# A change to a kernel

A Trainium2 kernel in raw Bass. Each change is traced through the code before it is run; then its result is given, and at the end why.

## The inputs

From the reference program:

~~~python
D_MODEL = 2048
BATCH = 1
SEQ = 256
DEPTH = 1
MLA_HEADS = 8
QK_NOPE = 128
QK_ROPE = 64
V_HEAD = 128
Q_LORA = 512
KV_LORA = 512
ROPE_THETA = 10000.0
SWA_Q_HEADS = 16
SWA_KV_HEADS = 2
SWA_GROUP = SWA_Q_HEADS // SWA_KV_HEADS
SWA_HEAD_DIM = 64
WINDOW = 128
BLOCK = 128
REL_BUCKETS = 32
REL_MAX_DIST = 128
MLP_HIDDEN = 4 * D_MODEL
EPS = 1e-6
MLA_WIDTH = MLA_HEADS * V_HEAD
SWA_WIDTH = SWA_Q_HEADS * SWA_HEAD_DIM
MIX_WIDTH = MLA_WIDTH + SWA_WIDTH
SWA_KV_WIDTH = SWA_KV_HEADS * SWA_HEAD_DIM
IN_WIDTH = Q_LORA + KV_LORA + QK_ROPE + SWA_WIDTH + 2 * SWA_KV_WIDTH
IN_SPLIT_POINTS = (
    Q_LORA,
    Q_LORA + KV_LORA,
    Q_LORA + KV_LORA + QK_ROPE,
    Q_LORA + KV_LORA + QK_ROPE + SWA_WIDTH,
    Q_LORA + KV_LORA + QK_ROPE + SWA_WIDTH + SWA_KV_WIDTH,
)
N_MEM = 256
D_MIX = D_MODEL
D_DELTA = D_MIX // 2
D_CONV = D_MIX - D_DELTA
DN_HEADS = 8
DN_HEAD_DIM = D_DELTA // DN_HEADS
DN_CONV_W = 4
DN_CHUNK = 64
CF_CONV_W = 31
XA_HEADS = 4
def setup_inputs(seed=0):
    out = dict(first_inputs(seed))
    for name, value in second_inputs(seed + 1).items():
        if name != "x":
            out[name + "_2"] = value
    return out
def setup_inputs(seed=0):
    import zlib
    import numpy as np
    out = dict(_drawn_inputs(seed))
    spreads = {}
    factors = {'q_a_norm': 6.762,
     'kv_a_norm': 4.733,
     'sinks': 5.742,
     'norm_mix_g_2': 3.559,
     'dn_norm_g_2': 8.0,
     'cf_dw_b_2': 3.141,
     'cf_ln_g_2': 19.651,
     'cf_ln_b_2': 19.602,
     'norm_xa_g_2': 8.0,
     'norm_mem_g_2': 8.0,
     'norm_mlp_g_2': 12.626,
     'norm_final_g_2': 8.004}
    for name, (base, spread) in spreads.items():
        noise = np.random.default_rng([zlib.crc32(name.encode()), seed]).standard_normal(out[name].shape)
        drawn = base * np.exp(spread * noise) if base else spread * noise
        out[name] = __import__('jax').numpy.asarray(drawn.astype(out[name].dtype))
    for name, factor in factors.items():
        out[name] = (out[name] * factor).astype(out[name].dtype)
    return out
~~~

## The kernel

This version passes the check below. Parts that the changes do not touch are left out, as marked.

~~~python
from contextlib import ExitStack
import numpy as np
import concourse.bass as bass
from concourse import mybir
P = 128
F32 = mybir.dt.float32
F32R = mybir.dt.float32r
BF16 = mybir.dt.bfloat16
I32 = mybir.dt.int32
ALU = mybir.AluOpType
ACT = mybir.ActivationFunctionType
AX = mybir.AxisListType.X
ADD, SUB, MUL, MAX, MIN = ALU.add, ALU.subtract, ALU.mult, ALU.max, ALU.min
# ... lines 14 to 28 left out
def constants():
# ... lines 30 to 33 left out
    parts = [
# ... lines 35 to 38 left out
        ("le", (i <= j) * 1.0),
        ("gt", (i > j) * 1.0),
# ... lines 41 to 49 left out
    at, cols = 0, []
# ... lines 51 to 55 left out
class Waits:
    def __init__(self, engine):
        self.engine, self.passed = engine, {}
    def wait_ge(self, name, sem, value):
        if self.passed.get(name, 0) < value:
            self.passed[name] = value
            self.engine.wait_ge(sem, value)
# ... lines 63 to 68 left out
class Marks:
    def __init__(self, counted=None, sems=None):
        self.counted, self.sems = counted, sems
        self.count, self.value, self.emptied = {}, {}, {}
    def up(self, sig, *key, by=1, frees=None):
        n = self.count[sig] = self.count.get(sig, 0) + by
        self.value[(sig, *key)] = n
        for use in () if frees is None else frees if isinstance(frees, (list, tuple)) else (frees,):
            self.emptied.setdefault(use.n, {})[sig] = n
        return (self.sems and self.sems[sig]), by
    def note(self, sig, *key):
        self.value[(sig, *key)] = self.count[sig]
    def empties(self, use, sig):
        self.emptied.setdefault(use.n, {})[sig] = self.count[sig]
    def dma(self, sig, *key):
        return self.up(sig, *key, by=16)
    def at(self, sig, *key):
        if self.counted is None:
            return sig, None, 0
        return sig, self.sems[sig], self.counted.value[(sig, *key)]
# ... lines 89 to 96 left out
        self.bank, self.n, self.before = bank, n, before
# ... lines 98 to 108 left out
class Memory:
    def __init__(self, nc, A, out):
        base = -(-nc.sbuf_base // 64) * 64
        at = [base]
# ... lines 113 to 141 left out
        def arena(name, shape, off, dt=F32):
            return place(name, shape, dt, ar0 + off)[0]
# ... lines 144 to 157 left out
        self.PF = inht("PF", [P, 2 + 256], 29824)
        self.WARM = inht("WARM", [P, 384], 0)
        self.PC = arena("PC", [P, 2, 1024], 0)
        self.PS = arena("PS", [P, 2, 1344], 8192)
        self.BIAS = arena("BIAS", [P, 16, 2, P], 18944)
        self.CT = arena("CT", [P, 2, 8, 256], 35328, F32R)
        self.KD = arena("KD", [P, 2, 2, 2, 64], 51712)
        self.KRT = arena("KRT", [P, 256], 53760)
# ... lines 166 to 171 stand in the diff
        self.ND = inht("ND", [P, 2, P], 28800)
        self.Q = inht("Q", [P, 2, 1536], 0)
        self.KV = inht("KV", [P, 2, 2048], 12288)
        self.QST = inh("QST", [P, 8, 256], 0)
        self.KTD = inh("KTD", [P, 2, 256], 8192)
        self.PTS = [[inh(f"PTS0{i}", [P, 2, 3, P], 10240 + 3072 * i) for i in range(2)],
                    [arena("PTS10", [P, 2, 3, P], 68096), inht("PTS11", [P, 2, 3, P], 28672)]]
        self.S = arena("S", [P, 2, 2, 2, 2, P], 59904)
        self.HB = []
        for i, o in enumerate((0, 6144, 12288, 18432, 24576, 59904)):
# ... lines 182 to 230 left out
    def cst(self, name):
        a, b = CONST_COLS[name]
        return self.CST[:, a:b]
    def bank(self, use):
        return self.ps[use.bank][:, :]
# ... lines 236 to 247 left out
    def turned(self, nm, part, kt):
# ... lines 249 to 261 left out
    def proj(self, ci, tb, c0, w):
        return self.PC[:, tb, c0:c0 + w] if ci < 2 else self.PS[:, tb, c0 - 1024:c0 - 1024 + w]
# ... lines 264 to 298 left out
    def bank(self):
        i, before = self.empty.pop(0)
        self.uses += 1
        return Use(i, self.uses, before)
# ... lines 303 to 311 left out
        i, before = self.sums[gs][tb]
# ... lines 313 to 422 left out
def plan_all(A):
# ... lines 424 to 499 left out
    def gen_swa():
# ... lines 501 to 518 left out
        p.now("swa")
# ... lines 520 to 528 left out
        for hg in (par, par + 2):
# ... lines 530 to 564 left out
    def gen_mla(h):
        u = h % 6
        hq = (0, 0, 1, 1, 1, 2, 2, 2)[h]
        while (not p.had("swa") or not p.had("kv", h // 2) or not p.had("rope", hq)
# ... lines 569 to 609 left out
    p.until(("swa",))
# ... lines 611 to 620 left out
    def mlp(tag, norm, ev_last, by_block=None):
        def turn(u, e, ci):
# ... lines 623 to 630 left out
        def ev_up(e):
            def evict(ci, own, i):
# ... lines 633 to 635 left out
                p.bg.append(turn(u, e, ci))
# ... lines 637 to 914 left out
        for tb in range(2):
# ... lines 916 to 920 left out
def rows_sig(key, kt):
# ... lines 922 to 928 left out
    if key == "w_out":
        if kt < 8:
            return f"mla{kt % 6}.v", "y", kt
        return f"swa{(kt - 8) // 2 % 2}.v", "y", (kt - 8) // 2
# ... lines 933 to 959 left out
def tensor_program(pe, on, m, M, plan):
    up, at, freed = M.up, M.at, M.freed
    ident = m.cst("ident")
# ... lines 963 to 984 left out
    def half(x):
# ... lines 986 to 1002 left out
        M.note("gemm.t", "end", x.key)
# ... lines 1004 to 1017 left out
    def half_turned(x):
        XX = m.HT if x.key[:2] == "m1" else m.XT
        for n in range(4):
# ... lines 1021 to 1036 left out
            if n == 3:
                M.note("gemm.t", x.i)
        M.note("gemm.t", "end", x.key)
# ... lines 1040 to 1042 left out
        for tb in range(2):
# ... lines 1044 to 1072 left out
    def onehot_turn(k, b0, b1):
        on.wait_ge(*at("bias.v", "onehot", k))
        on.wait_ge(*at("prep.v", "idb"))
        for g2, b in enumerate((b0, b1)):
# ... lines 1077 to 1083 left out
            t.then_inc(*up("bias.t", "turn", k, g2))
    @named
    def bias(k, g2, b):
        bk = m.bank(b)
        on.wait_ge(*at("bias.a", "turned", k, g2))
# ... lines 1089 to 1102 left out
        for tb in range(2):
# ... lines 1104 to 1106 left out
    def swa_keys(b):
        bk = m.bank(b)
        on.wait_ge(*at("swa.v", "keys"))
# ... lines 1110 to 1115 left out
        t.then_inc(*up("swa.t", "keys"))
    @named
    def swa_queries(pr, b):
# ... lines 1119 to 1124 left out
        for i in range(2):
            for tb in range(2):
                c = 64 + 128 * (2 * pr + i)
                t = pe.transpose(bk[:, i * 256 + tb * P:i * 256 + (tb + 1) * P], m.PS[:, tb, c:c + 128], ident)
        t.then_inc(*up("swa.t", "queries", pr))
    @named
    def swa_scores(par, hg, odd, b0, b1):
        k0, k1 = m.bank(b0), m.bank(b1)
        g = hg // 2
        on.wait_ge(*at("swa.a", "keys"))
        for s in freed(b0) + freed(b1):
            on.wait_ge(*s)
        for i in range(2):
            pb, tile = odd * 64, 2 * hg + i
            on.wait_ge(*at("swa.a", "queries", tile // 2))
# ... lines 1140 to 1145 left out
        t.then_inc(*up(f"swa{par}.t", "scores", hg, odd))
    @named
    def swa_turn(par, hg, *bs):
        sb = m.S[:, par, :, :, :, :]
        on.wait_ge(*at(f"swa{par}.v", "divided", hg))
        for tb, b in enumerate(bs):
            for s in freed(b):
                on.wait_ge(*s)
            for i in range(4):
                t = pe.transpose(m.bank(b)[:, i * P:(i + 1) * P], sb[:, i % 2, i // 2, tb, :], ident)
            t.then_inc(*up(f"swa{par}.t", "turn", hg, tb))
# ... lines 1157 to 1162 stand in the diff
            on.wait_ge(*s)
# ... lines 1164 to 1173 stand in the diff
        st, bk = f"mla{h % 6}", m.bank(b0)
        for s in freed(b0):
            on.wait_ge(*s)
        for c in q_tile(h):
            on.wait_ge(*at("evq.a", c))
            on.wait_ge(*at("evq.v", c))
        for tb in range(2):
            pe.transpose(bk[:, tb * P:(tb + 1) * P], m.Q[:, tb, 192 * h:192 * h + 128], ident)
        on.wait_ge(*at("rope.v", hq))
        for tb in range(2):
            t = pe.transpose(bk[:, 256 + tb * P:256 + (tb + 1) * P], m.Q[:, tb, 192 * h + 64:192 * h + 192], ident)
        t.then_inc(*up(st + ".t", "queries", h))
        bk = m.bank(b1)
        on.wait_ge(*at("evkv.a", h // 2))
        on.wait_ge(*at("evkv.v", h // 2))
        for s in freed(b1):
            on.wait_ge(*s)
        for tb in range(2):
# ... lines 1192 to 1195 left out
        st, bk, B = f"mla{h % 6}", m.bank(b), m.HB[h % 6]
# ... lines 1197 to 1207 left out
        st, bk = f"mla{h % 6}", m.bank(b)
# ... lines 1209 to 1215 left out
    def mla_value(h, b):
        st, bk, B = f"mla{h % 6}", m.bank(b), m.HB[h % 6]
# ... lines 1218 to 1220 left out
        v0, v1 = (m.KV[:, tb, 256 * h + 128:256 * h + 256] for tb in range(2))
        pe.matmul(bk[:, 0:256], v0, B["PT"][:, 0:256], stop=False, start=True)
        pe.matmul(bk[:, 128:256], v1, B["PT"][:, 256:384], start=False, stop=True).then_inc(*up(st + ".t", "value", h))
    @named
    def gate_turn(c, *bs):
        on.wait_ge(*at("mix.v", "gated", c))
        for pr, b in enumerate(bs):
# ... lines 1228 to 1236 left out
    def qkv_turn(kind, c, n, *bs):
        on.wait_ge(*at("mix.a", 4 + n))
        on.wait_ge(*at("mix.v", 4 + n))
        for pr, b in enumerate(bs):
# ... lines 1241 to 1247 left out
            t.then_inc(*up("qkv.t", "turn", n, pr))
    @named
    def v_turn(c, n, *bs):
        on.wait_ge(*at("qkv.v", "mul", n))
        for tb, b in enumerate(bs):
# ... lines 1253 to 1258 left out
    def qk_sum(n, *bs):
        qe = m.QE[n % 2][:, :, :].rearrange("p c t -> p (c t)")
        on.wait_ge(*at("qkv.a", "square", n))
        for pr, b in enumerate(bs):
            for s in freed(b):
                on.wait_ge(*s)
            pe.matmul(m.bank(b), m.cst("ones"), qe[:, pr * 512:(pr + 1) * 512],
                      start=True, stop=True).then_inc(*up("qkv.t", "sum", n, pr))
    @named
    def gates_sum(b):
# ... lines 1269 to 1272 left out
        for i in range(2):
            t = pe.matmul(bk[:, 8 * i:8 * i + 8], m.cst("le"), gv[:, i, :], start=True, stop=True)
        t.then_inc(*up("gates.t", "sum"))
    @named
    def cln_mean(b):
        for s in freed(b):
            on.wait_ge(*s)
        for c in range(8):
            on.wait_ge(*at("cconv.v", "added", 58 + c // 4))
            t = pe.matmul(m.bank(b)[:, 0:256], m.cst("mean"), m.AC[:, c, :], start=c == 0, stop=c == 7)
        t.then_inc(*up("cln.t", "mean"))
    @named
    def cln_var(b):
# ... lines 1286 to 1288 left out
        for c in range(8):
            t = pe.matmul(m.bank(b)[:, 0:256], m.cst("mean"), m.LNA[:, c, :], start=c == 0, stop=c == 7)
# ... lines 1291 to 1294 left out
    def d_steps(b, *bs):
        on.wait_ge(*at("delta.v", "decay", b))
        for hb, use in enumerate(bs):
            for s in freed(use):
                on.wait_ge(*s)
            pe.matmul(m.bank(use), m.cst("ones"), MI[:, 4 * hb:4 * hb + 4, :].rearrange("p h c -> p (h c)"),
# ... lines 1301 to 1303 left out
    def d_rows(b, *bs):
        on.wait_ge(*at("delta.v", "beta", b))
        for hb, use in enumerate(bs):
            for s in freed(use):
                on.wait_ge(*s)
            pe.matmul(m.bank(use), m.cst("ones"), MI[:, 4 * hb:4 * hb + 4, :].rearrange("p h c -> p (h c)"),
# ... lines 1310 to 1312 left out
    def d_pairs(b, hb, b0, b1, b2):
# ... lines 1314 to 1316 left out
        for s in freed(b0):
            on.wait_ge(*s)
        for i in range(4):
            k = m.KTn[:, 4 * hb + i, lo:hi]
            t = pe.matmul(m.bank(b0)[:, i * P:(i + 1) * P], k, k, start=True, stop=True)
# ... lines 1322 to 1324 left out
        for s in freed(b1):
            on.wait_ge(*s)
        for i in range(4):
            h = 4 * hb + i
            t = pe.matmul(m.bank(b1)[:, i * P:(i + 1) * P], m.KTn[:, h, lo:hi], m.QTn[:, h, lo:hi],
# ... lines 1330 to 1336 left out
    def turn_inverse(b, li, bs):
        for hb, use in enumerate(bs):
# ... lines 1339 to 1343 left out
            t.then_inc(*up("delta.t", "turn", b, li, hb))
# ... lines 1345 to 1351 left out
    def d_left(b, li, *bs):
        on.wait_ge(*at("delta.v", "level", b, li))
        for hb, use in enumerate(bs):
            on.wait_ge(*at("delta.a", "turned", b, li - 1, hb))
# ... lines 1356 to 1363 left out
    def d_right(b, li, *bs):
        for hb, use in enumerate(bs):
# ... lines 1366 to 1374 left out
    def d_seen(*bs):
        for hb, use in enumerate(bs):
# ... lines 1377 to 1385 left out
    def d_new(b, *bs):
        on.wait_ge(*at("delta.v", "vb", b))
        for hb, use in enumerate(bs):
# ... lines 1389 to 1427 left out
        for tb in range(2):
# ... lines 1429 to 1445 left out
    def x_turn(h, *bs):
# ... lines 1447 to 1449 left out
        for pr, b in enumerate(bs):
# ... lines 1451 to 1466 left out
        for tb in range(2):
# ... lines 1468 to 1482 left out
    def x_value(h, *bs):
        on.wait_ge(*at("xattn.a", "probs", h))
        on.wait_ge(*at("ld_vx"))
        for pr, b in enumerate(bs):
# ... lines 1487 to 1493 left out
            t.then_inc(*up("xattn.t", "value", h, pr))
# ... lines 1495 to 1497 left out
def scalar_program(act, on, m, M, plan):
    up, at, last, freed, dma = M.up, M.at, M.last, M.freed, M.dma
# ... lines 1500 to 1511 left out
    def rsqrt(sig, rs, ss, lv, scale):
        act.activation(lv, ss, ACT.Ln, scale=scale, bias=m.cst("eps")).then_inc(*up(sig))
# ... lines 1514 to 1524 left out
    def split_first(kk):
# ... lines 1526 to 1528 left out
        act.activation(m.WH[:, 0, cs], m.Wt[:, 0, cs], ACT.Copy).then_inc(*up("wsplit.a", 0, kk))
    @named
    def split(i, w):
# ... lines 1532 to 1535 left out
        act.activation(m.WH[:, i % NR, 0:2 * w], m.Wt[:, slot % NW, h * 2 * w:(h + 1) * 2 * w], ACT.Copy).then_inc(
            *up("wsplit.a", i))
    @named
    def norm_turn(nm, c, pr, b):
# ... lines 1540 to 1544 left out
        for kt in (k0, k0 + 1):
            act.activation(m.turned(nm, 0, kt), bk[:, (kt - k0) * 256:(kt - k0 + 1) * 256], ACT.Copy,
                           scale=m.g1(GAIN[nm], kt)).then_inc(*up(nm + ".a", "high", kt))
        M.empties(b, nm + ".a")
    @named
    def norm_rows(nm, c):
        for tb in range(2):
            on.wait_ge(*at("evlm1.v", c, tb))
            square_sum(nm + ".a", m.h_chunk(tb, c), m.small2(nm + ".sums1", 4)[:, tb, c:c + 1])
            M.note(nm + ".a", "row", c, tb)
    @named
    def norm_squares(nm, c):
        n = CHUNKS[nm]
        for tb in range(2):
# ... lines 1559 to 1561 left out
        M.note(nm + ".a", "squares")
    @named
    def norm_scale(nm):
# ... lines 1565 to 1567 left out
        if nm == "lnmix":
            on.wait_ge(*at(nm + ".v", "sum1"))
            rsqrt(nm + ".a", r1, ss, lv, scale)
            M.note(nm + ".a", "r1")
        on.wait_ge(*at(nm + ".v", "sum"))
        rsqrt(nm + ".a", rs, ss, lv, scale)
        M.note(nm + ".a", "rs")
# ... lines 1575 to 1583 left out
    def onehot_turn(k, *bs):
        if k:
            on.wait_ge(*at("bias.t", "bias", k - 1, 1))
        for g2, b in enumerate(bs):
            on.wait_ge(*at("bias.t", "turn", k, g2))
            act.activation(m.OHT[:, g2, :], m.bank(b).bitcast(BF16), ACT.Copy).then_inc(
                *up("bias.a", "turned", k, g2, frees=b))
    @named
    def bias(k, g2, b):
# ... lines 1593 to 1597 left out
        act.activation(m.BIAS[:, :, blk, k0:k0 + 32].rearrange("p h k -> p k h"),
                       m.bank(b).rearrange("p (k h) -> p k h", h=16), ACT.Copy).then_inc(
            *up("bias.a", "end", frees=b))
    @named
    def ev_win(ci, c0, w, acc, i):
        on.wait_ge(*at("gemm.t", i))
        on.wait_ge(*at("ln1.v", "scale"))
        act.activation(m.proj(ci, 0, c0, w), m.bank(acc[0])[:, 0:w], ACT.Copy, scale=m.small("ln1.rs", 2)[:, 0:1]
                       ).then_inc(*up("evwin.a", ci, frees=acc[0]))
    @named
    def swa_keys(b):
        on.wait_ge(*at("swa.t", "keys"))
        on.wait_ge(*at("ln1.v", "done", 15))
        on.wait_ge(*at("ln1.a", "squares"))
        act.activation(m.KTD[:, :, :].rearrange("p g t -> p (g t)"), m.bank(b), ACT.Copy).then_inc(
            *up("swa.a", "keys", frees=b))
    @named
    def swa_queries(pr, b):
        on.wait_ge(*at("swa.t", "queries", pr))
        act.activation(m.QST[:, 2 * pr:2 * pr + 2, :].rearrange("p a t -> p (a t)"), m.bank(b), ACT.Copy).then_inc(
            *up("swa.a", "queries", pr, frees=b))
# ... lines 1619 to 1626 left out
    def swa_scores(par, hg, odd, b0, b1):
        st = f"swa{par}"
        on.wait_ge(*at(st + ".t", "scores", hg, odd))
        swa_spare()
        if hg >= 2:
            on.wait_ge(*at(st + ".t", "turn", hg - 2, 1))
        act.activation(m.S[:, par, odd, :, :, :].rearrange("p i b k -> p (i b k)"), m.bank(b0), ACT.Copy).then_inc(
            *up(st + ".a", "scores", hg, odd, frees=b0))
    @named
    def swa_exp(par, hg, part):
        st = f"swa{par}"
        mx, ms, es, sums = (m.small(f"{st}.{n}", 8) for n in ("mx", "ms", "es", "sum"))
        v = m.S[:, par, :, :, :, :].rearrange("p o i b k -> p (o i b) k")
        on.wait_ge(*at(st + ".v", "shift", hg))
        if part == 0:
            act.activation(es, ms, ACT.Exp).then_inc(*up(st + ".a"))
        for i in range(4 * part, 4 * part + 4):
            act.activation(v[:, i, :], v[:, i, :], ACT.Exp, bias=mx[:, i:i + 1], accum_out=sums[:, i:i + 1]).then_inc(
                *up(st + ".a", "exp", hg))
# ... lines 1646 to 1659 stand in the diff
    def swa_value(par, hg, b):
        st, kt = f"swa{par}", 8 + 2 * hg
        on.wait_ge(*at(st + ".t", "value", hg))
        on.wait_ge(*at(*last_use_of_win()))
        high(st + ".a", ("y", hg), flat(m.XT[:, 0, kt:kt + 2, :]), m.bank(b))
    @named
    def ev_tok(key, c0, w, acc, i):
        kind, c = key[:-1], int(key[-1])
# ... lines 1668 to 1673 left out
        act.activation(dst[:, 0, c0:c0 + w], m.bank(acc[0])[:, 0:w], ACT.Copy, scale=m.small(nm + ".rs", 2)[:, 0:1]
                       ).then_inc(*up(f"ev{kind}.a", c, frees=acc[0]))
    def mla_free(h):
# ... lines 1677 to 1681 left out
        if h >= 6:
            on.wait_ge(*at(f"mla{h % 6}.t", "value", h - 6))
    @named
    def mla_turn(h, hq, b0, b1):
        st, bk, B = f"mla{h % 6}", m.bank(b0), m.HB[h % 6]
        on.wait_ge(*at(st + ".t", "queries", h))
        mla_free(h)
        act.activation(B["QQ"][:, :], bk, ACT.Copy).then_inc(*up(st + ".a", "queries", h, frees=b0))
    @named
    def mla_exp(h):
        st, pp = f"mla{h % 6}", m.HB[h % 6]["PP"]
# ... lines 1693 to 1699 left out
    def mla_probs(h, b):
        st = f"mla{h % 6}"
        on.wait_ge(*at(st + ".t", "probs", h))
        act.activation(m.HB[h % 6]["PT"][:, :], m.bank(b)[:, 0:384], ACT.Copy).then_inc(
            *up(st + ".a", "probs", h, frees=b))
    @named
    def mla_value(h, b):
        st = f"mla{h % 6}"
        on.wait_ge(*at(st + ".t", "value", h))
# ... lines 1709 to 1711 left out
    def ev_up(tag, n, e, ci, own, i):
        for j in range(4):
# ... lines 1714 to 1716 left out
            act.activation(m.XL[tag][:, n % 2, j, :], m.bank(own[j])[:, 256:512], ACT.Copy).then_inc(
# ... lines 1718 to 1729 left out
    def sig_log(sig, o):
# ... lines 1731 to 1733 left out
        act.activation(o, o, ACT.Ln, bias=m.cst("ones")[:, 0:1]).then_inc(*up(sig))
    @named
    def ev_mix(ci, c0, w, acc, i):
# ... lines 1737 to 1744 left out
        if ci < 2:
            act.activation(m.GA[:, 0, ci * 512:(ci + 1) * 512], o, ACT.Copy, scale=rs).then_inc(*up("mix.a", ci))
        elif ci < 4:
            if ci == 3:
                on.wait_ge(*at("mix.v", "gated", 0))
            act.activation(m.GE[:, 0, :], o, ACT.Copy, scale=rs).then_inc(*up("mix.a", ci))
        elif ci < 10:
            on.wait_ge(*(at("mix.t", "gated", 1, 1) if ci == 4 else at("qkv.t", "turn", ci - 5, 1)))
            act.activation(m.QB[:, 0, :], o, ACT.Copy, scale=rs).then_inc(*up("mix.a", ci))
        else:
            on.wait_ge(*at("qkv.t", "turn", 5, 1))
            on.wait_ge(*at("qkv.v", "tap", 5))
            act.activation(m.ZZ[:, 0, z0:z0 + wz], o[:, 0:wz], ACT.Copy, scale=rs).then_inc(*up("mix.a", ci))
            if wz < w:
                act.activation(m.BA[:, 0, :], o[:, wz:w], ACT.Copy, scale=rs).then_inc(*up("mix.a", "gates"))
        M.empties(acc[0], "mix.a")
# ... lines 1761 to 1768 left out
    def gate_log(c):
        sig_log("mix.a", m.QE2[:, :, :])
        M.note("mix.a", "log", c)
# ... lines 1772 to 1776 left out
    def gate_turn(c, *bs):
        on.wait_ge(*at("mix.v", "pad"))
        for pr, b in enumerate(bs):
            ct = 4 * c + 2 * pr
            on.wait_ge(*at("mix.t", "gated", c, pr))
            act.activation(m.CP[:, ct:ct + 2, 30:286], m.bank(b).rearrange("p (c t) -> p c t", c=2), ACT.Copy).then_inc(
                *up("mix.a", "turned", c, pr, frees=b))
    @named
    def conv_tap(k, j, g):
        on.wait_ge(*at("mix.a", "turned", 1, 1))
# ... lines 1787 to 1789 left out
        for i in range(4):
            w = 8 * j + 4 * g + i
            act.activation(m.PRD[k % 2][:, i, :], m.CP[:, 4 * g + i, j:j + 256], ACT.Copy, scale=m.CFW[:, w:w + 1]
                           ).then_inc(*up("cconv.a", k))
    @named
    def qkv_turn(kind, c, n, *bs):
        on.wait_ge(*at("mix.v", "pad2"))
        for pr, b in enumerate(bs):
            on.wait_ge(*at("qkv.t", "turn", n, pr))
            if n:
                on.wait_ge(*at("qkv.v", "tap", n - 1))
            act.activation(m.QC[:, 2 * pr:2 * pr + 2, 3:259], m.bank(b).rearrange("p (c t) -> p c t", c=2), ACT.Copy
                           ).then_inc(*up("qkv.a", "turned", n, frees=b))
    @named
    def qkv_tap(kind, c, n, j):
        if j:
            return
        on.wait_ge(*at("qkv.a", "turned", n))
# ... lines 1808 to 1811 left out
        for i in range(4):
            w = "qkv".index(kind) * 8 + 4 * c + i
            act.activation(m.QA[n % 2][:, i, :], m.QC[:, i, 0:256], ACT.Copy, scale=m.DNW[:, w:w + 1]).then_inc(
                *up("qkv.a", "tap", n, i))
    @named
    def qkv_abs(n):
# ... lines 1818 to 1824 left out
        M.note("qkv.a", "abs", n)
    @named
    def qkv_log(n):
# ... lines 1828 to 1831 left out
        act.activation(qe, qe, ACT.Ln, bias=m.cst("ones")[:, 0:1]).then_inc(*up("qkv.a", "log", n))
# ... lines 1833 to 1838 left out
    def v_turn(c, n, *bs):
# ... lines 1840 to 1844 left out
        for tb, b in enumerate(bs):
            on.wait_ge(*at("qkv.t", "v", c, tb))
            act.activation(m.VT[:, tb, 4 * c:4 * c + 4, :].rearrange("p h d -> p (h d)"), m.bank(b), ACT.Copy).then_inc(
# ... lines 1848 to 1854 left out
    def qk_sum(n, *bs):
        qe = flat(m.QE[n % 2][:, :, :])
        for pr, b in enumerate(bs):
            on.wait_ge(*at("qkv.t", "sum", n, pr))
            act.activation(qe[:, pr * 512:(pr + 1) * 512], m.bank(b), ACT.Ln, bias=m.cst("eps")).then_inc(
# ... lines 1860 to 1866 left out
    def gates_exp():
# ... lines 1868 to 1873 left out
        act.activation(nx, nx, ACT.Ln, bias=m.cst("ones")[:, 0:1]).then_inc(*up("gates.a", "nx"))
# ... lines 1875 to 1897 left out
    def cln_log(g4):
# ... lines 1899 to 1902 left out
        act.activation(m.LNA[:, cs, :], m.LNA[:, cs, :], ACT.Ln, bias=m.cst("ones")[:, 0:1]).then_inc(
# ... lines 1904 to 1913 left out
    def cln_high():
        for c in range(2):
            on.wait_ge(*at("cln.v", "mul", c))
            xs_free()
            act.activation(m.HT[:, 0, 8 + 4 * c:12 + 4 * c, :], m.LNA[:, 4 * c:4 * c + 4, :], ACT.Copy).then_inc(
                *up("cln.a", "high", c))
    @named
    def ev_spill(name, ci, c0, w, acc, i):
# ... lines 1922 to 1927 left out
        act.activation(m.KVS[:, 0, :], m.bank(acc[0]), ACT.Copy, scale=m.small("lnmem.rs", 2)[:, 0:1]).then_inc(
# ... lines 1929 to 1946 left out
    def d_pairs(b, hb, b0, b1, b2):
# ... lines 1948 to 1952 left out
        act.activation(heads((KB0, KB1)[b], hb), m.bank(b2), ACT.Copy).then_inc(*up("delta.a", "kb", b, hb, frees=b2))
    def turn_inverse(b, li, bs):
        if li == 0 and b:
            on.wait_ge(*at("out0.v", "sum"))
        for hb, use in enumerate(bs):
            on.wait_ge(*at("delta.t", "turn", b, li, hb))
            if li:
                on.wait_ge(*at("delta.a", "left", b, li, 1))
            act.activation(heads(MI, hb), m.bank(use), ACT.Copy).then_inc(
                *up("delta.a", "turned", b, li, hb, frees=use))
# ... lines 1963 to 1969 left out
    def d_left(b, li, *bs):
        if li > 1:
            on.wait_ge(*at("delta.t", "right", b, li - 1, 1))
        for hb, use in enumerate(bs):
            on.wait_ge(*at("delta.t", "left", b, li, hb))
            act.activation(heads(m.E0, hb), m.bank(use), ACT.Copy).then_inc(*up("delta.a", "left", b, li, hb, frees=use))
    @named
    def d_new(b, *bs):
        on.wait_ge(*at("delta.t", "left", b, 5, 1))
        for hb, use in enumerate(bs):
            on.wait_ge(*at("delta.t", "new", b, hb))
            act.activation(heads(DT, hb), m.bank(use), ACT.Copy).then_inc(*up("delta.a", "new", b, hb, frees=use))
    @named
    def d_out(b, *bs):
        for hb in range(2):
            on.wait_ge(*at("delta.t", "out", b, hb))
            act.activation(m.VT[:, b, 4 * hb:4 * hb + 4, :].rearrange("p h c -> p (h c)"), m.bank(bs[2 * hb]), ACT.Copy
                           ).then_inc(*up("delta.a", "out", b, hb, frees=bs[2 * hb]))
            if b == 0:
                on.wait_ge(*at("delta.t", "state", b, hb))
                act.activation(m.QTn[:, 4 * hb:4 * hb + 4, 0:P],
                               m.bank(bs[2 * hb + 1]).rearrange("p (h c) -> p h c", h=4), ACT.Copy).then_inc(
# ... lines 1992 to 2003 left out
    def o_rsqrt(b):
# ... lines 2005 to 2007 left out
        M.note(f"out{b}.a", "rs")
    @named
    def o_turn(pr, b):
        on.wait_ge(*at("turn_o.t", pr))
        xs_free()
        act.activation(flat(m.HT[:, 0, 2 * pr:2 * pr + 2, :]), m.bank(b), ACT.Copy, scale=m.COL2[:, 2:3]).then_inc(
# ... lines 2014 to 2026 left out
    def z_log(b, i):
# ... lines 2028 to 2031 left out
        act.activation(o, o, ACT.Ln, bias=m.cst("ones")[:, 0:1]).then_inc(*up("silu_z.a", "log", b, i))
# ... lines 2033 to 2041 left out
    def xk_turn(pr, b):
# ... lines 2043 to 2046 left out
        act.activation(flat(m.XKT[:, 2 * pr:2 * pr + 2, :]), m.bank(b), ACT.Copy).then_inc(
            *up("xattn.a", "keys", pr, frees=b))
    @named
    def ev_xq(ci, acc, i):
# ... lines 2051 to 2055 left out
        act.activation(m.QX[:, ci % 2, 0, :], m.bank(acc[0]), ACT.Copy, scale=m.small("lnxa.rs", 2)[:, 0:1]).then_inc(
            *up("xattn.a", "evict", ci, frees=acc[0]))
    def x_free(h):
        if h >= 2:
            on.wait_ge(*at("xattn.t", "value", h - 2, 1))
# ... lines 2061 to 2063 left out
    def x_turn(h, *bs):
        for pr, b in enumerate(bs):
            on.wait_ge(*at("xattn.t", "queries", h, pr))
            x_free(h)
            act.activation(flat(m.QXT[:, h % 2, 2 * pr:2 * pr + 2, :]), m.bank(b), ACT.Copy).then_inc(
                *up("xattn.a", "queries", h, pr, frees=b))
    @named
    def x_exp(h, b):
# ... lines 2072 to 2074 left out
        for tb in range(2):
# ... lines 2076 to 2078 left out
        M.empties(b, "xattn.a")
    @named
    def x_probs(h, b):
        on.wait_ge(*at("xattn.t", "probs", h))
        x_free(h)
        act.activation(m.PXT[:, h % 2, :, :].rearrange("p m t -> p (m t)"), m.bank(b), ACT.Copy).then_inc(
            *up("xattn.a", "probs", h, frees=b))
    @named
    def x_value(h, *bs):
        on.wait_ge(*at("gemm.t", "end", "w_out_2"))
        for pr, b in enumerate(bs):
            kt = 4 * h + 2 * pr
            on.wait_ge(*at("xattn.t", "value", h, pr))
            high("xattn.a", ("y", kt // 2), flat(m.HT[:, 0, kt:kt + 2, :]), m.bank(b))
    @named
    def ev_last(ci, c0, w, tb, acc, i):
        on.wait_ge(*at("last.v", "sum", ci, tb))
        square_sum("last.a", m.H[:, tb, c0:c0 + w], m.small2("last.sums", 4)[:, tb, ci:ci + 1])
        M.note("last.a", "squares", tb)
    @named
    def finish(tb):
# ... lines 2100 to 2102 left out
        M.note("last.a", "rs", tb)
        on.wait_ge(*at("last.v", "rs", tb))
        for c in (1, 3) if tb == 0 else (3,):
            d = m.FO[:, tb, c * 512:(c + 1) * 512]
            on.wait_ge(*at("last.v", "gain", c, tb))
            act.activation(d, d, ACT.Copy, scale=rs).then_inc(*up("last.a", "out", tb, c))
# ... lines 2109 to 2117 left out
def vector_program(dve, on, m, M, plan):
    up, at, last = M.up, M.at, M.last
# ... lines 2120 to 2141 left out
    def split_first(kk):
# ... lines 2143 to 2146 left out
        dve.tensor_tensor(m.WL[:, 0, cs], m.Wt[:, 0, cs], m.WH[:, 0, cs].bitcast(F32), SUB).then_inc(
            *up("wsplit.v", 0, kk))
    @named
    def split(i, w):
# ... lines 2151 to 2155 left out
        dve.tensor_tensor(m.WL[:, i % NR, 0:2 * w], m.Wt[:, slot % NW, h * 2 * w:(h + 1) * 2 * w],
                          m.WH[:, i % NR, 0:2 * w].bitcast(F32), SUB).then_inc(*up("wsplit.v", i))
    @named
    def norm_turn(nm, c, pr, b):
# ... lines 2160 to 2164 left out
        for kt in (k0, k0 + 1):
            dve.scalar_tensor_tensor(m.turned(nm, 1, kt), bk[:, (kt - k0) * 256:(kt - k0 + 1) * 256],
                                     m.g1(GAIN[nm], kt), m.turned(nm, 0, kt).bitcast(F32), MUL, SUB).then_inc(
# ... lines 2168 to 2170 left out
        for tb in range(2):
# ... lines 2172 to 2177 left out
    def norm_scale(nm):
# ... lines 2179 to 2199 left out
        M.note(sig, "scale")
# ... lines 2201 to 2208 left out
    def bias_parts():
# ... lines 2210 to 2213 left out
        dve.tensor_copy(m.IDB[:, :], m.cst("ident")).then_inc(*up("prep.v", "idb"))
# ... lines 2215 to 2221 left out
        dve.tensor_tensor(m.RB1[:, 0, :], m.RBP[:, :], m.RBB[:, 0, :], SUB).then_inc(*up("prep.v"))
    @named
    def bias_rest(b):
# ... lines 2225 to 2227 left out
        dve.tensor_tensor(m.RB1[:, 1, :], m.RB1[:, 0, :], m.RBB[:, 1, :], SUB).then_inc(*up("prep.v"))
# ... lines 2229 to 2235 left out
    def distance():
# ... lines 2237 to 2243 left out
        dve.copy_predicated(ND[:, 1, :], m.cst("ge").bitcast(I32), TMP[:, 0, :]).then_inc(*up("bias.v"))
# ... lines 2245 to 2247 left out
    def above(k):
        blk, hf = divmod(k, 2)
        nd = m.ND[:, blk, hf * 64:hf * 64 + 64].unsqueeze(2).to_broadcast([P, 64, 33])
        thr = m.cst("bounds").unsqueeze(1).to_broadcast([P, 64, 33])
# ... lines 2252 to 2254 left out
    def onehot(k):
        on.wait_ge(*at("bias.v", "above", k))
        if k:
            on.wait_ge(*at("bias.t", "turn", k - 1, 1))
        dve.tensor_tensor(m.OH[:, :, :], m.CC[:, :, 0:32], m.CC[:, :, 1:33], SUB).then_inc(*up("bias.v", "onehot", k))
    @named
    def bias(k, g2, b):
# ... lines 2262 to 2266 left out
        dve.tensor_tensor(m.BIAS[:, :, 0, k0:k0 + 32].rearrange("p h k -> p k h"),
                          m.bank(b).rearrange("p (k h) -> p k h", h=16),
                          m.cst("negq")[:, k0:k0 + 32].unsqueeze(2).to_broadcast([P, 32, 16]), ADD).then_inc(
# ... lines 2270 to 2273 left out
    def angle_steps():
# ... lines 2275 to 2278 left out
        for tb in range(2):
            dve.tensor_scalar(ang[:, tb, :], m.cst("inv"), m.PF[:, tb:tb + 1], None, MUL).then_inc(*up(sig))
# ... lines 2281 to 2283 left out
        dve.tensor_scalar(turns, turns, MAGIC, None, SUB).then_inc(*up(sig))
# ... lines 2285 to 2287 left out
        dve.tensor_scalar(big, big, MAGIC, 4096.0, SUB, MUL).then_inc(*up(sig))
        on.wait_ge(*last(sig))
        dve.tensor_tensor(small, turns, big, SUB).then_inc(*up(sig, "steps"))
# ... lines 2291 to 2314 left out
    def rope_halves(c):
        if c == "k":
            v, nh, o = m.PS[:, :, 0:64].unsqueeze(2), 1, 0
# ... lines 2318 to 2323 left out
    def rope_products(c):
        nh, x1, x2, t = rope_halves(c)
        cos, sin = (m.CS[:, i, :, :].unsqueeze(2).to_broadcast([P, 2, nh, 32]) for i in range(2))
# ... lines 2327 to 2340 left out
    def rope_sums(c):
        nh, x1, x2, t = rope_halves(c)
        on.wait_ge(*at("rope.v", "products", c))
        if c == "k":
            x1, x2 = (m.KZ[:, :, o:o + 32].unsqueeze(2) for o in (64, 96))
        dve.tensor_tensor(x1, t[0], t[1], SUB).then_inc(*up("rope.v"))
        dve.tensor_tensor(x2, t[2], t[3], ADD).then_inc(*up("rope.v", c))
    @named
    def krope_turn(b):
        on.wait_ge(*at("rope.t", "k"))
        dve.tensor_copy(m.KRT[:, :], m.bank(b)[:, 0:256]).then_inc(*up("rope.v", "kt", frees=b))
    @named
    def swa_keys(b):
        on.wait_ge(*at("evwin.a", 4))
        on.wait_ge(*at("evwin.v", 4))
        for tb in range(2):
# ... lines 2357 to 2362 stand in the diff
        on.wait_ge(*at("ld_late"))
        for odd in range(2):
            dve.tensor_copy(SINK2.rearrange("p (g o i) -> p g o i", o=2, i=2)[:, :, odd, :],
                            m.SINK[:, :].rearrange("p (g i o) -> p g i o", i=2, o=2)[:, :, :, odd]).then_inc(
                *up("swa.v", "sinks"))
    def swa_rows(par):
        return m.S[:, par, :, :, :, :].rearrange("p o i b k -> p (o i b) k")
    def swa_spare():
# ... lines 2371 to 2374 left out
    def swa_masked(par, hg, odd, b1):
        st, sb = f"swa{par}", m.S[:, par, odd, :, :, :]
# ... lines 2377 to 2379 left out
        dve.copy_predicated(sb[:, :, 1, :], m.cst("ge").bitcast(I32).unsqueeze(1).to_broadcast([P, 2, P]),
                            m.bank(b1)[:, 0:256].rearrange("p (h k) -> p h k", h=2)).then_inc(*up(st + ".v", frees=b1))
# ... lines 2382 to 2387 left out
    def swa_largest(par, hg, odd):
        st, mx = f"swa{par}", m.small(f"swa{par}.mx", 8)
# ... lines 2390 to 2393 left out
    def swa_shift(par, hg):
        st = f"swa{par}"
        mx, ms = m.small(st + ".mx", 8), m.small(st + ".ms", 8)
        sk = SINK2[:, 4 * hg:4 * hg + 4].unsqueeze(2).to_broadcast([P, 4, 2])
        m3 = mx.rearrange("p (h b) -> p h b", b=2)
        on.wait_ge(*at(st + ".v", "largest", hg, 1))
        on.wait_ge(*at("swa.v", "sinks"))
        dve.tensor_tensor(m3, m3, sk, MAX).then_inc(*up(st + ".v"))
        on.wait_ge(*last(st + ".v"))
        dve.tensor_tensor(ms.rearrange("p (h b) -> p h b", b=2), sk, m3, SUB).then_inc(*up(st + ".v"))
        dve.tensor_scalar(mx, mx, -1.0, None, MUL).then_inc(*up(st + ".v", "shift", hg))
    @named
    def swa_divide(par, hg):
        st, v = f"swa{par}", swa_rows(par)
        es, sums, rd = (m.small(f"{st}.{n}", 8) for n in ("es", "sum", "rd"))
        on.wait_ge(*at(st + ".a", "exp", hg))
        dve.tensor_tensor(sums, sums, es, ADD).then_inc(*up(st + ".v"))
        on.wait_ge(*last(st + ".v"))
        dve.reciprocal(rd, sums).then_inc(*up(st + ".v"))
        on.wait_ge(*last(st + ".v"))
        dve.tensor_tensor(v, v, rd.unsqueeze(2).to_broadcast([P, 8, P]), MUL).then_inc(*up(st + ".v", "divided", hg))
    @named
    def swa_turn(par, hg, b0, b1):
        st = f"swa{par}"
        on.wait_ge(*at(st + ".t", "turn", hg, 1))
        if hg >= 2:
            on.wait_ge(*at(st + ".t", "value", hg - 2))
# ... lines 2421 to 2429 stand in the diff
        on.wait_ge(*at(st + ".a", "y", hg))
        on.wait_ge(*at(*last_use_of_win()))
        dve.tensor_tensor(flat(m.XT[:, 1, kt:kt + 2, :]), m.bank(b), flat(m.XT[:, 0, kt:kt + 2, :]).bitcast(F32), SUB
                          ).then_inc(*up(st + ".v", "y", hg, frees=b))
    @named
    def ev_tok(key, c0, w, acc, i):
        kind, c = key[:-1], int(key[-1])
        nm, dst = ("ln_c0", m.Q) if kind == "q" else ("ln_c1", m.KV)
# ... lines 2438 to 2444 left out
    def mla_free(h):
# ... lines 2446 to 2450 left out
        if h >= 6:
            on.wait_ge(*at(f"mla{h % 6}.t", "value", h - 6))
    @named
    def mla_turn(h, hq, b0, b1):
        st = f"mla{h % 6}"
        on.wait_ge(*at(st + ".t", "keys", h))
        mla_free(h)
        dve.tensor_copy(m.HB[h % 6]["KN"][:, :], m.bank(b1)[:, 0:256]).then_inc(*up(st + ".v", "keys", h, frees=b1))
    @named
    def mla_scores(h, b):
        st, bk, pp = f"mla{h % 6}", m.bank(b), m.HB[h % 6]["PP"]
# ... lines 2462 to 2465 left out
        dve.scalar_tensor_tensor(pp[:, 0:128], bk[:, 0:128], sc, m.cst("negq"), MUL, ADD).then_inc(*up(st + ".v"))
# ... lines 2467 to 2475 left out
        st, pp = f"mla{h % 6}", m.HB[h % 6]["PP"]
# ... lines 2477 to 2483 left out
    def mla_value(h, b):
        st = f"mla{h % 6}"
        on.wait_ge(*at(st + ".a", "y", h))
        on.wait_ge(*at(*last_use_of_win()))
        dve.tensor_tensor(m.XT[:, 1, h, :], m.bank(b)[:, 0:256], m.XT[:, 0, h, :].bitcast(F32), SUB).then_inc(
# ... lines 2489 to 2491 left out
        for tb in range(2):
# ... lines 2493 to 2526 left out
    def hid_low(tag, u, e, ci):
        for pr in range(2):
# ... lines 2529 to 2532 left out
            dve.tensor_tensor(m.hidden_pair(tag, 1, e % 2, k), flat(m.U2[tag][:, u, 2 * pr:2 * pr + 2, :]),
                              m.hidden_pair(tag, 0, e % 2, k).bitcast(F32), SUB).then_inc(
# ... lines 2535 to 2544 left out
    def ev_mix(ci, c0, w, acc, i):
# ... lines 2546 to 2559 left out
        elif ci < 10:
            on.wait_ge(*(at("mix.t", "gated", 1, 1) if ci == 4 else at("qkv.t", "turn", ci - 5, 1)))
            dve.tensor_scalar(m.QB[:, 1, :], o, rs, None, MUL).then_inc(*up("mix.v", ci))
        else:
            on.wait_ge(*at("qkv.t", "turn", 5, 1))
# ... lines 2565 to 2568 left out
        M.empties(acc[1], "mix.v")
    @named
    def gate_min(c):
        on.wait_ge(*at("mix.a", "log", c))
        dve.scalar_tensor_tensor(m.QE2[:, :, :], m.GE[:, :, :], 0.0, m.QE2[:, :, :], MIN, SUB).then_inc(
# ... lines 2574 to 2581 left out
    def conv_first():
        cb = GCOL["cf_dw_b_2"]
        on.wait_ge(*at("mix.a", "turned", 1, 1))
# ... lines 2585 to 2598 left out
    def qkv_tap(kind, c, n, j):
# ... lines 2600 to 2607 left out
        if j == 3:
            M.note("qkv.v", "tap", n)
    @named
    def qkv_min(n):
        on.wait_ge(*at("qkv.a", "log", n))
        dve.scalar_tensor_tensor(qkv_exps(n), flat(m.QA[n % 2][:, :, :]), 0.0, qkv_exps(n), MIN, SUB).then_inc(
# ... lines 2614 to 2620 left out
    def qk_scale(kind, c, n):
# ... lines 2622 to 2626 left out
        M.note("qkv.v", kind, c)
    @named
    def gates_in():
# ... lines 2630 to 2634 left out
        dve.tensor_tensor(x, m.BA[:, :, 8:16], m.ALOG[:, 8:16].unsqueeze(1).to_broadcast([P, 2, 8]), ADD).then_inc(
# ... lines 2636 to 2641 left out
    def gates_beta():
# ... lines 2643 to 2651 left out
        dve.scalar_tensor_tensor(gv, x, -1.0, gl[:, 0:1, :].to_broadcast([P, 2, 8]), MUL, MUL).then_inc(
# ... lines 2653 to 2663 left out
    def center(g4, b):
        cs = slice(4 * g4, 4 * g4 + 4)
        mean = m.bank(b)[:, 0:256].unsqueeze(1).to_broadcast([P, 4, 256])
        on.wait_ge(*at("cln.t", "mean"))
        dve.tensor_tensor(m.AC[:, cs, :], m.AC[:, cs, :], mean, SUB).then_inc(*up("cln.v", "centered", g4, frees=b))
# ... lines 2669 to 2688 left out
    def cln_scale(g4):
# ... lines 2690 to 2692 left out
        dve.tensor_tensor(m.LNA[:, cs, :], m.AC[:, cs, :], m.LNR[:, :].unsqueeze(1).to_broadcast([P, 4, 256]), MUL
# ... lines 2694 to 2701 left out
    def cln_min(g4):
        cs = slice(4 * g4, 4 * g4 + 4)
        on.wait_ge(*at("cln.a", "log", g4))
        dve.scalar_tensor_tensor(m.LNA[:, cs, :], m.AC[:, cs, :], 0.0, m.LNA[:, cs, :], MIN, SUB).then_inc(
# ... lines 2706 to 2712 left out
    def cln_low():
        for c in range(2):
            on.wait_ge(*at("cln.a", "high", c))
            xs_free()
            dve.tensor_tensor(m.HT[:, 1, 8 + 4 * c:12 + 4 * c, :], m.LNA[:, 4 * c:4 * c + 4, :],
                              m.HT[:, 0, 8 + 4 * c:12 + 4 * c, :].bitcast(F32), SUB).then_inc(*up("cln.v", "low", c))
# ... lines 2719 to 2736 left out
    def bc(v, n=8):
        return v.unsqueeze(2).to_broadcast([P, n, P])
    def mk(name, n=8):
        return m.cst(name).unsqueeze(1).to_broadcast([P, n, P])
# ... lines 2741 to 2753 left out
    def decay(b):
        dve.tensor_tensor(MI[:, :, :], bc(gv[:, b, :]), mk("le"), MUL).then_inc(*up("delta.v", "decay", b))
# ... lines 2756 to 2760 left out
    def d_steps(b, *bs):
        for hb, use in enumerate(bs):
# ... lines 2763 to 2765 left out
            dve.tensor_tensor(DT[:, hs, :], h3(m.bank(use)), bc(gc[:, b, hs], 4), SUB).then_inc(
                *up("delta.v", "steps", b, frees=use))
    @named
    def d_beta(b):
        on.wait_ge(*at("delta.t", "steps", b, 1))
        dve.tensor_tensor(MI[:, :, :], bc(be[:, b, :]), mk("ident"), MUL).then_inc(*up("delta.v", "beta", b))
        on.wait_ge(*at("delta.v", "steps", b))
        dve.tensor_tensor(DT[:, :, :], DT[:, :, :], mk("negt"), ADD).then_inc(*up("delta.v", "masked", b))
    @named
    def d_rows(b, *bs):
        for hb, use in enumerate(bs):
# ... lines 2777 to 2783 left out
    def d_pairs(b, hb, b0, b1, b2):
# ... lines 2785 to 2787 left out
        dve.tensor_tensor(AT[:, hs, :], AT[:, hs, :], h3(m.bank(b0)), MUL).then_inc(*up("delta.v", "pairs", b, frees=b0))
        on.wait_ge(*at("delta.t", "qk", b, hb))
        on.wait_ge(*at("delta.a", "exp", b))
        dve.tensor_tensor(QK[:, hs, :], DT[:, hs, :], h3(m.bank(b1)), MUL).then_inc(
            *up("delta.v", "qk", b, hb, frees=b1))
    @named
    def d_lev1(b):
        delta_prev(b)
        on.wait_ge(*at("delta.v", "pairs", b))
        dve.tensor_tensor(BT[:, :, :], AT[:, :, :], mk("lev1"), MUL).then_inc(*up("delta.v", "level", b, 0))
        if b == 0:
            dve.tensor_copy(dl.unsqueeze(2), DT[:, :, P - 1:P]).then_inc(*up("delta.v", "dl"))
    @named
    def d_first(b):
        on.wait_ge(*at("delta.v", "level", b, 0))
        for hb in range(2):
            hs = slice(4 * hb, 4 * hb + 4)
            dve.tensor_tensor(MT[:, hs, :], mk("ident", 4), BT[:, hs, :], SUB).then_inc(*up("delta.v", "right", b, 0, hb))
    @named
    def d_lev2(b, *bs):
# ... lines 2808 to 2810 left out
        dve.tensor_tensor(DT[:, :, :], AT[:, :, :], mk("lev2"), MUL).then_inc(*up("delta.v", "level", b, 1))
    @named
    def d_left(b, li, *bs):
        if li + 1 < len(LEVELS):
            on.wait_ge(*(at("delta.v", "right", b, 0, 1) if li == 1 else at("delta.t", "left", b, li - 1, 1)))
            dve.tensor_tensor(bts[(li + 1) % 2][:, :, :], AT[:, :, :], mk(f"lev{LEVELS[li + 1]}"), MUL).then_inc(
                *up("delta.v", "level", b, li + 1))
    @named
    def d_right(b, li, *bs):
        for hb, use in enumerate(bs):
# ... lines 2821 to 2823 left out
            dve.tensor_tensor(MT[:, hs, :], MT[:, hs, :], h3(m.bank(use)), SUB).then_inc(
# ... lines 2825 to 2837 left out
    def d_seen(*bs):
        for hb, use in enumerate(bs):
# ... lines 2840 to 2851 left out
    def d_state(*bs):
        for hb, use in enumerate(bs):
# ... lines 2854 to 2880 left out
    def o_turn(pr, b):
# ... lines 2882 to 2884 left out
        dve.scalar_tensor_tensor(lo, m.bank(b), m.COL2[:, 2:3], hi.bitcast(F32), MUL, SUB).then_inc(
            *up("turn_o.v", "done", pr, frees=b))
    @named
    def z_min(b, i):
        o = m.ZT[:, i, :]
        on.wait_ge(*at("silu_z.a", "log", b, i))
        dve.scalar_tensor_tensor(o, m.Z[i][:, b, :], 0.0, o, MIN, SUB).then_inc(*up("silu_z.v", "min", b, i))
# ... lines 2892 to 2926 left out
        for tb in range(2):
# ... lines 2928 to 2965 left out
    at, dma = M.at, M.dma
# ... lines 2967 to 3064 left out
def build(nc, A, out):
# ... lines 3066 to 3071 left out
    with ExitStack() as ctx:
        sems = {n: ctx.enter_context(nc.semaphore(n.replace(".", "_"))) for n in counted.count}
        M = Marks(counted, sems)
# ... lines 3075 to 3102 left out
~~~

## The check

Each version is built for the chip and then run in the instruction-level simulator with its race detector on. The run must end, and the outputs must be finite and agree with the reference within bounds. A version can fail by a data race, a semaphore race, a deadlock, NaN or inf, wrong values, a read of memory that it has not written, or a refusal by the build. The simulator fills memory that was never written with NaN and refuses most reads of bytes that still belong to an earlier tile.

## Change 1, to the kernel above

~~~diff
--- before.py
+++ after.py
@@ -166,6 +166,7 @@
         self.RT = arena("RT", [P, 4, 256], 54784)
         self.TMP = arena("TMP", [P, 2, P], 58880)
         self.KZ = arena("KZ", [P, 2, P], 58880)
+        self.DV = arena("DV", [P, 2, 64], 71680)
         self.CC = inht("CC", [P, 64, 33], 16384, BF16)
         self.OH = inht("OH", [P, 64, 32], 20608, BF16)
         self.OHT = inht("OHT", [P, 2, 1024], 24704, BF16)
@@ -1157,6 +1158,7 @@
     @named
     def swa_value(par, hg, b):
         bk, g = m.bank(b), hg // 2
+        on.wait_ge(*at("swa.v", "values"))
         on.wait_ge(*at(f"swa{par}.a", "turned", hg))
         on.wait_ge(*at(f"swa{par}.v", "turned", hg))
         for s in freed(b):
@@ -1164,10 +1166,10 @@
         for i in range(4):
             pb = ((4 * hg + i) % 2) * 64
             o = bk[pb:pb + 64, (i // 2) * 256:(i // 2) * 256 + 256]
-            v0, v1 = (m.PS[:, tb, 1216 + 64 * g:1280 + 64 * g] for tb in range(2))
+            v0 = m.PS[:, 0, 1216 + 64 * g:1280 + 64 * g]
             pt = m.PTS[par][i // 2]
             pe.matmul(o, v0, pt[:, i % 2, 0:2, :].rearrange("p a q -> p (a q)"), stop=False, start=True)
-            t = pe.matmul(o[:, 128:256], v1, pt[:, i % 2, 2, :], start=False, stop=True)
+            t = pe.matmul(o[:, 128:256], m.DV[:, g, :], pt[:, i % 2, 2, :], start=False, stop=True)
         t.then_inc(*up(f"swa{par}.t", "value", hg))
     @named
     def mla_turn(h, hq, b0, b1):
@@ -1646,14 +1648,14 @@
     @named
     def swa_turn(par, hg, b0, b1):
         st = f"swa{par}"
-        on.wait_ge(*at(st + ".t", "turn", hg, 0))
         if hg >= 2:
             on.wait_ge(*at(st + ".t", "value", hg - 2))
-        for i in range(2):
-            act.activation(m.PTS[par][i][:, :, 0, :],
-                           m.bank(b0)[:, 256 * i:256 * i + 256].rearrange("p (h q) -> p h q", h=2), ACT.Copy).then_inc(
-                *up(st + ".a", "turned", hg))
-        M.empties(b0, st + ".a")
+        for tb, b in enumerate((b0, b1)):
+            on.wait_ge(*at(st + ".t", "turn", hg, tb))
+            for i in range(2):
+                act.activation(m.PTS[par][i][:, :, tb, :],
+                               m.bank(b)[:, 256 * i:256 * i + 256].rearrange("p (h q) -> p h q", h=2), ACT.Copy
+                               ).then_inc(*up(st + ".a", "turned", hg, frees=b))
     def high(sig, key, out, b):
         act.activation(out, b, ACT.Copy).then_inc(*up(sig, *key))
     @named
@@ -2357,6 +2359,8 @@
             for g in range(2):
                 src = m.PS[:, tb, 1088 + 64 * g:1152 + 64 * g].unsqueeze(1).to_broadcast([P, 2, 64])
                 dve.tensor_copy(m.KD[:, tb, g, :, :], src).then_inc(*up("swa.v", "keys"))
+        v0, v1 = (m.PS[:, tb, 1216:1344].rearrange("p (g d) -> p g d", g=2) for tb in range(2))
+        dve.tensor_tensor(m.DV[:, :, :], v1, v0, SUB).then_inc(*up("swa.v", "values"))
     SINK2 = m.small("sink2", 16)
     @named
     def swa_sinks():
@@ -2421,9 +2425,8 @@
         swa_spare()
         for i in range(2):
             bv = m.bank(b1)[:, 256 * i:256 * i + 256].rearrange("p (h q) -> p h q", h=2)
-            for j, mk in ((1, "gt"), (2, "le")):
-                dve.tensor_tensor(m.PTS[par][i][:, :, j, :], bv, m.cst(mk).unsqueeze(1).to_broadcast([P, 2, P]), MUL
-                                  ).then_inc(*up(st + ".v", "turned", hg, frees=b1))
+            dve.tensor_tensor(m.PTS[par][i][:, :, 2, :], bv, m.cst("le").unsqueeze(1).to_broadcast([P, 2, P]), MUL
+                              ).then_inc(*up(st + ".v", "turned", hg, frees=b1))
     @named
     def swa_value(par, hg, b):
         st, kt = f"swa{par}", 8 + 2 * hg
~~~

### Trace

1. The hunks, in order.
 - `Memory`: a new tile `DV`, `[P, 2, 64]` fp32, at arena offset 71680.
 - PE `swa_value`: one added wait on `swa.v` "values". The second matmul's stationary operand changes from `v1` to `m.DV[:, g, :]`.
 - ACT `swa_turn`: now loops over `b0` and `b1`, writing planes `tb` = 0 and 1 of `PTS[par][i]`. Each copy increments `swa{par}.a` "turned" with `frees=b`.
 - DVE `swa_keys`: one added subtract into `DV`, signalling "values".
 - DVE `swa_turn`: plane 1 (the `gt` product) is dropped. Plane 2 (the `le` product) still comes from `b1`.

2. Space and overlap of `DV`. It takes 2*64*4 = 512 bytes, 71680 to 72192. `PTS10` is 2*3*128*4 = 3072 bytes from 68096, ending at 71168. `S` is 2*2*2*2*128*4 = 8192 bytes from 59904, ending at 68096, exactly where `PTS10` begins. `KZ` ends at 59904. `DV` touches none of the printed tiles. The arena's end and lines 144 to 157 and 182 to 230 are left out, so a later tenant of these bytes cannot be tested here.

3. Who writes `DV` before its first read? DVE `swa_keys` first executes `on.wait_ge(*at("evwin.a", 4))` and `on.wait_ge(*at("evwin.v", 4))`. The values sit at `PS` columns 1216 to 1343, that is projection columns 2240 to 2367. Chunk 4 of 512-wide pieces starts at 2048 and ends at IN_WIDTH = 512+512+64+1024+256 = 2368. Both token blocks of that chunk are therefore waited for. `v0` and `v1` have shape [128, 2, 64], as does `DV`. Both SBUF inputs start at partition 0, so the VectorE quadrant hazard does not arise. PE then waits on `at("swa.v", "values")`, attached to the subtract itself. The write is ordered before the read.

4. Does the added `swa.v` increment disturb "keys" or "sinks"? `up` records the running count under each key during counting, so "keys" stays at its fourth increment and "sinks" moves by one with its producers. Waits look values up by key. No count goes stale.

5. Are the values still right? Plane 0 is query block 0's turned probabilities. Block 1's row has 128 mixed columns: `copy_predicated` with `ge` puts one key block where key <= query, the other elsewhere. The old sum was v0*(gt part) + v1*(le part). The new one uses the whole turned plane 1 with v0, plus (v1 - v0)*(le part), which equals v0*(gt + le) + (v1 - v0)*le = v0*gt + v1*le. The constants `(i <= j)` and `(i > j)` partition every entry, so the identity holds. Rounding of the fp32 difference is small.

6. The matmul operands: `v0` is [128, 64], moving `pt[:, i % 2, 0:2, :]` is 256 columns; `DV[:, g, :]` is [128, 64], moving 128 columns to `o[:, 128:256]`. Flags are unchanged: `start=True` then `start=False` on columns written by the first. Head group hg = 0 and 1 use g = 0; 2 and 3 use g = 1. Shapes match.

7. Plane writes and reuse. For hg = 0 and 1 ACT has no "value" wait. For hg = 2, par 0, it waits for "value", 0, before overwriting planes 0 and 1. DVE keeps the same wait for plane 2. PE waits for both "turned" keys; ACT's fourth increment now carries the last value, covering two copies from each bank. The planes are disjoint, so ACT and DVE do not write the same bytes. The `swa_spare()` wait for ACT already ran in its `swa_scores` for this group, earlier on the queue.

8. Can ACT's new wait on "turn", hg, 1 deadlock? PE `swa_turn` issues tb = 0 and then tb = 1, waiting only for "divided" and `freed(b)`. The freeing of `b1` belongs to an earlier use of that bank, not to this group's ACT copies. No cycle appears in the printed lines.

9. Freeing of `b1`. `up(..., frees=b)` stores the last count per signal in `emptied[use.n]`, so `b1` now has entries from both `swa{par}.a` and `swa{par}.v`. The next owner's `freed` can wait for both. The early release is closed.

10. Who reads bank `b1`, and when? ACT, trip tb = 1: `on.wait_ge(*at(st + ".t", "turn", hg, tb))`, then two copies of `m.bank(b)[:, 256 * i:256 * i + 256]`. DVE: `on.wait_ge(*at(st + ".t", "turn", hg, 1))`, the same hg - 2 wait, `swa_spare()`, then two reads of the same columns of `m.bank(b1)`. For hg = 0, both start from the same PE increment. Is anything between them?

11. The printed DVE lines wait for no `swa{par}.a` "turned", and ACT waits for no `swa{par}.v` "turned". The body of DVE `swa_spare` is left out, but it takes no group, parity or bank argument, so it cannot name this group's ACT copy. DVE does one bank, ACT does two copies from `b0` first; an overlap is likely, and no semaphore excludes it either way.

12. The Trainium skill's PSUM page says no two engines may access one bank and quadrant at once, ScalarE read with VectorE read included, and that colliding reads return wrong data with a `PSUM_COLLISION` error. Both engines span all 128 partitions here, all four quadrants. Before the change ACT read only `b0` and DVE only `b1`, so the pair never met. Elsewhere, where the two share a bank, as in `swa_value`, DVE first waits on `at(st + ".a", "y", hg)`. This pair lacks such a wait.

13. Weighing: `DV` is produced and ordered, the algebra holds, and the frees are complete. The unordered ACT and DVE reads of `b1`, repeated for every head group, are the one fault found and would be met at the first `swa_turn`. The residual doubt is whether the detector counts two reads of one bank. The forecast is a PSUM bank conflict.

Verdict before the run: it fails with a data race (chance of passing: 22 in 100).

### Result

The version failed with a data race.

~~~text
PsumBankConflict: PSUM bank conflict (core 0): DVE READ(ps7) and the earlier Activation READ(ps7) both use PSUM bank 7, partitions 0-31, and nothing orders them: the earlier instruction is Activation instruction #129 and engine DVE is only synchronized with Activation instructions through #125.
Prior Instruction I-1383 : ACT Activation out=[dt.float32@PTS01_97_set+128:[[768, 128], [384, 2], [1, 128]]] in=[dt.float32@ps7_set+256:[[512, 128], [1, 256]], 0, 1, 0] func=ActivationFunctionType.Copy  update:S[swa0_a]++1
Current Instruction I-5403 : DVE TensorTensor wait:S[swa0_t]>=4 out=[dt.float32@PTS00_96_set+256:[[768, 128], [384, 2], [1, 128]]] in=[dt.float32@ps7_set:[[512, 128], [1, 256]], dt.float32@CST_55_set+289:[[2114, 128], [0, 2], [1, 128]]] op=AluOpType.mult  update:S[swa0_v]++1
~~~

## Trying a fix

Steps 10 to 12 found it. ACT I-1383 (#129) is trip `tb` = 1, `i` = 1, reading `ps7`, which is `b1`, into `PTS01`. DVE I-5403 reads `ps7` for `PTS00` plane 2, ordered only through Activation #125. DVE needs a wait on ACT's "turned" for this `hg`.

~~~diff
--- before.py
+++ after.py
@@ -2424,4 +2424,5 @@
             on.wait_ge(*at(st + ".t", "value", hg - 2))
         swa_spare()
+        on.wait_ge(*at(st + ".a", "turned", hg))
         for i in range(2):
             bv = m.bank(b1)[:, 256 * i:256 * i + 256].rearrange("p (h q) -> p h q", h=2)
~~~

The key holds the count of ACT's fourth copy, so both DVE reads of `b1` follow both ACT reads. ACT `swa_turn` waits only for PE's turns and an older value, so no cycle shows in the printed lines. No count or space changes. The remaining risks are a left-out tenant of `DV`'s bytes, and a left-out order of the queues that puts this ACT work behind later DVE work. Both look small. Chance of passing: 87 in 100.

The patched version passed the check.

The run confirms that the two engines are now ordered on `b1`; the patched version was not run on a chip. The patch cures the fault. The wait adds no more order than needed, since ACT's last copy is itself a read of `b1`. It gives up the overlap of DVE's products with ACT's copies and keeps every hunk of the change. The forecast's risks, a tenant of `DV`'s bytes and the queue order, rested on left-out lines, and the run met neither.

## Why change 1 failed

The deciding rule, stated by the message and the Trainium skill's PSUM page, is that two engines must be ordered on one bank and quadrant, even when both only read and their columns are disjoint. Before the change the lines were protected by the split: in `swa_turn` ACT read `b0` and DVE read `b1`. A chip would be harmed where the reads overlap, since the page measured wrong data there.

The trace in hindsight. The forecast was right. Step 12 decided it, after steps 10 and 11 found both engines released by one PE increment with nothing between them. The recounts agree: `DV` is 512 bytes ending at 72192, the values are projection columns 2240 to 2367, and "turned" rises four times on ACT per head group.

The result settles step 13's doubt: the detector does count two reads of one bank. It also bears out step 11, which rested on the left-out `swa_spare` body. Steps 2 and 9 rested on the left-out arena lines and `freed`. The patched version keeps the `DV` hunks and the ACT loop, so their placement and algebra passed the simulator.

To carry over. When a change gives one engine an access to a PSUM bank and quadrant that another engine also uses, look for an order between the two accesses, by a wait of one engine on the other or through a chain of waits. A shared wait on the TensorE producer does not order them, and read against read can collide too.
